# A change to a kernel

A Trainium2 kernel in raw Bass. Each change is traced through the code before it is run; then its result is given, and at the end why.

## The inputs

From the reference program:

~~~python
D_MODEL = 1024
BATCH = 1
SEQ = 1024
DEPTH = 2
SSD_HEADS = 8
SSD_HEAD_DIM = 64
SSD_GROUPS = 2
SSD_STATE = 128
SSD_CONV = 5
SSD_CHUNK = 128
SSD_INNER = SSD_HEADS * SSD_HEAD_DIM
SSD_XBC = SSD_INNER + 2 * SSD_GROUPS * SSD_STATE
GMLP_GROUPS = 4
GMLP_GROUP_DIM = 64
GMLP_WIDTH = GMLP_GROUPS * GMLP_GROUP_DIM
GMLP_CHUNK = 128
ATTN_HEADS = 4
ATTN_HEAD_DIM = 64
ATTN_WIDTH = ATTN_HEADS * ATTN_HEAD_DIM
ATTN_WINDOWS = (128, 512, 2048)
ATTN_DILATIONS = (1, 4, 16)
REL_BUCKETS = 32
REL_MAX_DISTANCE = 1024
MIX_WIDTH = SSD_INNER + GMLP_WIDTH + ATTN_WIDTH
IN_WIDTHS = (SSD_XBC, SSD_INNER, 2 * SSD_HEADS, GMLP_WIDTH, GMLP_WIDTH, ATTN_WIDTH, ATTN_WIDTH, ATTN_WIDTH)
IN_WIDTH = SSD_XBC + SSD_INNER + 2 * SSD_HEADS + 2 * GMLP_WIDTH + 3 * ATTN_WIDTH
FFN_DIM = 2816
FFN_CONV = 3
NORM_EPS = 1e-6
NEG_INF = -1e30
kernel_name = 'hybrid_ssd_gmlp_dilated_attn_encoder'
_drawn_inputs = setup_inputs
def setup_inputs(seed: int = 0) -> dict:
    key = jax.random.key(seed)
    ks = jax.random.split(key, 24)
    nrm = lambda k, shape, scale: jax.random.normal(k, shape, jnp.float32) * scale
    dt0 = jnp.exp(jax.random.uniform(ks[5], (DEPTH, 2, SSD_HEADS), jnp.float32,
                                     math.log(1e-3), math.log(1e-1)))
    return {
        'x': nrm(ks[0], (BATCH, SEQ, D_MODEL), 1.0),
        'mix_norm_gain': 1.0 + nrm(ks[1], (DEPTH, D_MODEL), 0.02),
        'w_in': nrm(ks[2], (DEPTH, D_MODEL, IN_WIDTH), D_MODEL ** -0.5),
        'ssd_conv_w': nrm(ks[3], (DEPTH, SSD_CONV, SSD_XBC), SSD_CONV ** -0.5),
        'ssd_conv_b': nrm(ks[4], (DEPTH, SSD_XBC), 0.02),
        'ssd_dt_bias': dt0 + jnp.log(-jnp.expm1(-dt0)),
        'ssd_a_log': jnp.log(jax.random.uniform(ks[6], (DEPTH, 2, SSD_HEADS), jnp.float32, 1.0, 16.0)),
        'ssd_d': 1.0 + nrm(ks[7], (DEPTH, SSD_HEADS), 0.02),
        'ssd_out_gain': 1.0 + nrm(ks[8], (DEPTH, SSD_INNER), 0.02),
        'gmlp_v_gain': 1.0 + nrm(ks[9], (DEPTH, GMLP_WIDTH), 0.02),
        'gmlp_w_s': nrm(ks[10], (DEPTH, GMLP_GROUPS, GMLP_CHUNK, GMLP_CHUNK), GMLP_CHUNK ** -0.5),
        'gmlp_b_s': 1.0 + nrm(ks[11], (DEPTH, GMLP_GROUPS, GMLP_CHUNK), 0.02),
        'attn_q_gain': 1.0 + nrm(ks[12], (DEPTH, ATTN_HEAD_DIM), 0.02),
        'attn_k_gain': 1.0 + nrm(ks[13], (DEPTH, ATTN_HEAD_DIM), 0.02),
        'rel_bias_table': nrm(ks[14], (REL_BUCKETS, ATTN_HEADS), 0.2),
        'w_out': nrm(ks[15], (DEPTH, MIX_WIDTH, D_MODEL), MIX_WIDTH ** -0.5),
        'ffn_norm_gain': 1.0 + nrm(ks[16], (DEPTH, D_MODEL), 0.02),
        'ffn_w_up': nrm(ks[17], (DEPTH, D_MODEL, 2 * FFN_DIM), D_MODEL ** -0.5),
        'ffn_conv_w': nrm(ks[18], (DEPTH, FFN_CONV, 2 * FFN_DIM), FFN_CONV ** -0.5),
        'ffn_conv_b': nrm(ks[19], (DEPTH, 2 * FFN_DIM), 0.02),
        'ffn_w_down': nrm(ks[20], (DEPTH, FFN_DIM, D_MODEL), FFN_DIM ** -0.5),
    }
def setup_inputs(seed=0):
    import zlib
    import numpy as np
    out = dict(_drawn_inputs(seed))
    spreads = {}
    factors = {'ssd_d': 7.777,
     'ssd_out_gain': 3.649,
     'gmlp_v_gain': 7.428,
     'gmlp_b_s': 7.479,
     'attn_q_gain': 8.0,
     'attn_k_gain': 8.0,
     'rel_bias_table': 4.821,
     'ffn_norm_gain': 3.344,
     'ffn_conv_b': 3.377}
    for name, (base, spread) in spreads.items():
        noise = np.random.default_rng([zlib.crc32(name.encode()), seed]).standard_normal(out[name].shape)
        drawn = base * np.exp(spread * noise) if base else spread * noise
        out[name] = __import__('jax').numpy.asarray(drawn.astype(out[name].dtype))
    for name, factor in factors.items():
        out[name] = (out[name] * factor).astype(out[name].dtype)
    return out
~~~

## The kernel

This version passes the check below. Parts that the changes do not touch are left out, as marked.

~~~python
import concourse.bass as bass
from concourse import mybir
from contextlib import ExitStack
import numpy as np
F32 = mybir.dt.float32
F32R = mybir.dt.float32r
ALU = mybir.AluOpType
ACT = mybir.ActivationFunctionType
AX = mybir.AxisListType
P = 128
DEPTH, SEQ, DM = 2, 1024, 1024
KT = DM // P
NT = SEQ // P
HALF = 512
HEADS, HD, GROUPS, STATE = 8, 64, 2, 128
INNER = HEADS * HD
XBC_T = (INNER + 2 * GROUPS * STATE) // P
CONV = 5
GG, GW = 4, 256
AH_, AD, AW = 4, 64, 256
FFN = 2816
FT = FFN // P
UC = 256
NG = FFN // UC
XBC_U = XBC_T * P // UC
QKV_U, TOK_U = 3, 4
# ... lines 27 to 29 left out
SLOTS = 2
EPS = 1e-6
NBUCK = 32
STEPS = NT * AH_
A_XBC = QKV_U * NT
A_TOK = A_XBC + 2 * XBC_T
A_UP = A_TOK + TOK_U * NT
A_FILLS = A_UP + 8 * NG
A_BANK = ([0, 1, 2, 5, 3, 4, 6, 0] + [(1, 2, 0)[i % 3] for i in range(2 * NT)]
          + [i % 2 for i in range(2 * XBC_T + TOK_U * NT)])
B_FILLS = 4 * OUT_U + 16 * NG
BF = 2 * KT
W_ORDER = [(dt, th) for dt in range(4) for th in range(2)] + [(dt, th) for th in range(2) for dt in range(4, KT)]
T_ORDER = [(dt, th) for th in range(2) for dt in range(KT)]
# ... lines 44 to 47 left out
    for i, (_, th) in enumerate(norm_order(n)):
        if th in seen:
# ... lines 50 to 70 left out
        self.eng, self.sem, self.per = eng, sem, per_pass
# ... lines 72 to 79 left out
def trunk(nc, xT, wst, params, consts, onehot, lnrow, table, outT):
    xspill = nc.dram_tensor("xspill", (P, KT, SEQ), F32, kind="Internal").ap()
    xbc_d = nc.dram_tensor("xbc_d", (NT, P, XBC_T, P), F32, kind="Internal").ap()
# ... lines 83 to 87 left out
    with ExitStack() as ctx:
        top = [-(-nc.sbuf_base // 32) * 32]
        def place(name, shape, at=None, dt=F32):
            size = 4 * int(np.prod(shape[1:]))
            if at is None:
                at = top[0]
                top[0] += -(-size // 32) * 32
            return nc.alloc_sbuf_tensor_at(name, shape, dt, offset=at)
        RAW = place("RAW", [P, 2, 1024])
        WH = place("WH", [P, SLOTS, 2048], dt=F32R)
# ... lines 98 to 115 stand in the diff
        EA = place("EA", [P, 16])
        VSS = place("VSS", [P, NT])
        VR = place("VR", [P, NT])
        YSS = place("YSS", [P, NT, 2])
# ... lines 120 to 125 stand in the diff
        QGN = place("QGN", [P, 1])
        ident, tri_f, tri_b, ones = (CST[:, i * P:(i + 1) * P] for i in range(4))
# ... lines 128 to 134 left out
        x_at = top[0]
        top[0] += KT * SEQ * 4
        X = place("X", [P, KT, SEQ], x_at)
# ... lines 138 to 143 stand in the diff
        SQ = place("SQ", [P, 4, HALF], u_at + 24576)
        HF = place("HF", [P, 4, HALF], u_at + 32768)
        ROW = place("ROW", [AH_, 2 * SEQ], u_at + 40992)
# ... lines 147 to 164 stand in the diff
        JUNK = place("JUNK", [P, GROUPS, 256], u_at + 16384)
# ... lines 166 to 172 stand in the diff
        CVG = place("CVG", [P, 2, SEQ], u_at + 24608)
        CVV = place("CVV", [P, 2, SEQ], u_at + 32800)
# ... lines 175 to 193 left out
        PS = ctx.enter_context(nc.psum_tensor("PS", [P, 8, HALF], F32))
        def sem(name):
            return ctx.enter_context(nc.semaphore(name))
# ... lines 197 to 201 left out
        a_full, a_free, b_full, b_free = sem("a_full"), sem("a_free"), sem("b_full"), sem("b_free")
# ... lines 203 to 207 left out
        wdt_ready, pad_zero = sem("wdt_ready"), sem("pad_zero")
# ... lines 209 to 212 left out
        gv_done, vinv_ready, vr_ready, v_step = sem("gv_done"), sem("vinv_ready"), sem("vr_ready"), sem("v_step")
        dtf_full, dtf_ready = sem("dtf_full"), sem("dtf_ready")
# ... lines 215 to 221 stand in the diff
            sem("ra_t_full"), sem("ra_bst"), sem("ra_xw"), sem("ra_s_full"), sem("ra_done"), sem("ra_step"))
        ast_ready, t_full, bst_ready, xs_ready = sem("ast_ready"), sem("t_full"), sem("bst_ready"), sem("xs_ready")
# ... lines 224 to 229 left out
        qsq_ready, qinv_ready, st_done = sem("qsq_ready"), sem("qinv_ready"), sem("st_done")
        qr_ready, qn_ready, qt_full, qt_ready, q_step = (
# ... lines 232 to 237 stand in the diff
        yn_ready, yt_full, yh_ready, yl_ready = sem("yn_ready"), sem("yt_full"), sem("yh_ready"), sem("yl_ready")
# ... lines 239 to 241 left out
        def settle(eng):
            eng.sem_inc(settled, 1)
        def bank(b, n=1):
            return PS[:, b, :] if n == 1 else PS[:, b:b + n, :].rearrange("p a b -> p (a b)")
        def half(th):
            return slice(th * HALF, (th + 1) * HALF)
        def own(h):
# ... lines 249 to 254 stand in the diff
                def unit(u):
                    for hf in range(2):
                        sp.wait_ge(w_ready, (l * UNITS + u) * 2 + hf + 1)
                        sp.dma_start(RAW[:, hf, :], wst[l * UNITS + u, hf]).then_inc(raw_full[hf], 16)
                if last - first == 1:
# ... lines 260 to 264 left out
            sp.dma_start(CST[:], consts[:, :]).then_inc(cst_in, 16)
            for i in range(4):
                k, th = slice(i % 2 * 4, i % 2 * 4 + 4), i // 2
                sp.dma_start(X[:, k, half(th)], xT[:, k, half(th)]).then_inc(x_in[i], 16)
            def toe(l, j):
                i, h = divmod(j, AH_)
                if j < 2:
                    sp.wait_ge(qt_full, l * 4 + 2)
                else:
                    sp.wait_ge(lg_ready, l * STEPS + j - 1)
# ... lines 275 to 277 left out
            def gates(l, c):
                sp.wait_ge(zg_used, l * NT + c + 1)
                sp.dma_start(ZG[:, c % 2], tok_d[0:4, :, c, :].rearrange("u p n -> p u n")
                             ).then_inc(zg_full[c % 2], 16)
            for l in range(DEPTH):
                if l == 0:
                    weights(l, 0, 4)
                    sp.wait_ge(row_sb, 1)
                    sp.dma_start(row_d[:, :], ROW[:]).then_inc(row_out, 16)
                    sp.wait_ge(row_out, 16)
# ... lines 288 to 291 left out
                    sp.wait_ge(toe_out, 16 * AH_)
# ... lines 293 to 301 left out
                for par in range(2):
                    sp.wait_ge(xbc_out[par], (l + 1) * 16 * (XBC_T // 2))
# ... lines 304 to 312 stand in the diff
                            settle(sp)
                        sp.wait_ge(av_done, (l + 1) * STEPS)
# ... lines 315 to 321 stand in the diff
                sp.wait_ge(yn_ready, (l + 1) * NT)
                sp.wait_ge(yt_full, 2 + (l + 1) * NT)
                sp.dma_start(X[:], xspill[:, :, :]).then_inc(x_back, 16)
                weights(l, 14, UNITS)
            sp.wait_ge(b_free, BF + 4 + DEPTH * B_FILLS)
            sp.dma_start(outT[:, :, :], X[:]).then_inc(y_out, 16)
            sp.wait_ge(y_out, 16)
        @block.gpsimd
        def _(pool):
            pool.sem_inc(w_ready, 2)
            with pool.Fori(0, DEPTH * UNITS // SLOTS) as r:
                for s in range(SLOTS):
                    for hf in range(2):
                        n = (r * SLOTS + s) * 2 + hf
                        pool.wait_ge(raw_full[hf], 16 * (r * SLOTS + s + 1))
                        if hf == 0:
                            pool.wait_ge(w_used, r * SLOTS + s + 1)
# ... lines 339 to 342 left out
                        nc.gpsimd.tensor_tensor(WL[:, s, hf * 1024:(hf + 1) * 1024], RAW[:, hf, :],
                                                hi.bitcast(F32), ALU.subtract).then_inc(w_ready, 1)
        @block.tensor
        def _(pe):
# ... lines 347 to 400 left out
            def tokens_part(s, t, k, b, release=False):
                tok, cols = slice(t * P, (t + 1) * P), slice(k * UC, (k + 1) * UC)
# ... lines 403 to 444 left out
            for l in range(DEPTH):
                a0, b0 = l * A_FILLS, l * B_FILLS
# ... lines 447 to 500 left out
                for f in range(2 * XBC_T):
                    if f in between:
                        between[f]()
                    u, (ct, th) = QKV_U + f // 4, divmod(f % 4, 2)
                    if f % 4 == 0:
                        unit_ready(l, u)
                    bank_ready(a0, A_XBC + f)
                    columns_tile(u, u % SLOTS, ct, th, A_BANK[A_XBC + f], f % 4 == 0).then_inc(a_full, 1)
# ... lines 509 to 520 stand in the diff
                    pe.wait_ge(pr_ready, sb + j + 1)
                    if sb + j:
                        pe.wait_ge(pta_ready, sb + j)
                        pe.wait_ge(ptd_ready, sb + j)
                    for t in range(NT):
                        last = nc.tensor.transpose(PS[:, 4 + t // 4, (t % 4) * P:(t % 4 + 1) * P],
                                                   LG[:, j % 2, t * P:(t + 1) * P], ident)
# ... lines 528 to 542 stand in the diff
                scores(0)
                for j in range(STEPS):
# ... lines 545 to 547 left out
                    tokens_tile(a0, A_TOK + j, u, t)
                    if j + 1 < STEPS:
                        scores(j + 1)
# ... lines 551 to 565 stand in the diff
                    pe.wait_ge(ra_bst, n + 1)
                    pe.wait_ge(ra_xw, n + 1)
                    if not first:
                        pe.wait_ge(ra_done, n)
                    for g in range(GROUPS):
                        last = nc.tensor.matmul(PS[:, 2 + 3 * par, g * 256:(g + 1) * 256],
# ... lines 572 to 589 stand in the diff
                    ra_state(i - 1, 1 - par)
# ... lines 591 to 593 left out
                def chunk_turn(i2, par):
# ... lines 595 to 615 left out
                def chunk(i2, par, end):
# ... lines 617 to 620 left out
                    for d in range(2):
                        for g in range(GROUPS):
                            cols = slice(g * 256, (g + 1) * 256)
# ... lines 624 to 635 left out
                    pe.sem_inc(xbs_used, 1)
# ... lines 637 to 639 left out
                    for g in range(GROUPS):
                        last = nc.tensor.matmul(PS[:, 7, g * 256:(g + 1) * 256], BC[:, 0, g, :],
# ... lines 642 to 648 stand in the diff
                        sums(n + 1, 1)
                    pe.wait_ge(xs_ready, n + 1)
                    pe.wait_ge(chunk_done, 1 + n)
                    for g in range(GROUPS):
                        pe.wait_ge(w_masked, 2 + n * 2 + g + 1)
                        for h in range(4):
                            e = g * 4 + h
# ... lines 656 to 662 stand in the diff
                for c in range(NT):
                    chunk(c // 2, c % 2, c == NT - 1)
                pe.wait_ge(yz_ready, 2 + (l + 1) * NT)
                for c in range(NT):
                    n, par = l * NT + c, c % 2
                    pe.wait_ge(yl_ready, 1 + n)
                    for k in (4, 5, 6, 7, 0, 1, 2, 3):
# ... lines 670 to 676 stand in the diff
                n = 2 * l + 1
                for i, (dt, th) in enumerate(W_ORDER):
                    u, ct = divmod(dt, 2)
                    s = (IN_U + u) % SLOTS
# ... lines 681 to 687 left out
                def up(g, unit, s, part):
                    columns_unit(l, unit, s, a0 + A_UP + g * 8 + part * 4, True)
                def down(g, unit, s, spread=False):
                    unit_ready(l, unit)
                    pe.wait_ge(act_ready, 1 + (l * NG + g) * 2 + 2)
                    n0 = b0 + 4 * OUT_U + g * 16
                    for i, (dt, th) in enumerate(T_ORDER):
                        if spread and i == 10:
                            norm_spread(2 * l + 2, 0)
                        if spread and i == 13:
                            norm_back(2 * l + 2, 0)
                        tok = half(th)
                        pe.wait_ge(b_free, BF + n0 + i + 1)
                        for k in range(2):
                            last = mm3(bank(4 + i % 4), wtile(s, k * 1024 + dt * P),
                                       (AHI[:, k, tok], ALO[:, k, tok]), k == 0, k == 1,
                                       w_used if i == k == 0 else None)
                        last.then_inc(b_full, 1)
# ... lines 706 to 718 stand in the diff
            A = nc.scalar.activation
            def squares(n, b_value, first, end):
                for i in range(first, end):
# ... lines 722 to 732 left out
                    A(to, X[:, dt, half(th)], ACT.Square).then_inc(sq_ready, 1)
            def root(n, th):
                act.wait_ge(inv_ready, 2 * n + th + 1)
                A(IR[:, th], MS[:, th], ACT.Sqrt).then_inc(rs_ready, 1)
            def high_norm(n, th, first, end):
                for k in range(first, end):
                    i = (2 * n + th) * KT + k
                    act.wait_ge(hf_ready, i + 1)
# ... lines 741 to 747 stand in the diff
                high_norm(0, 0, 0, 4)
# ... lines 749 to 787 left out
            for l in range(DEPTH):
                a0, b0 = l * A_FILLS, l * B_FILLS
# ... lines 790 to 827 left out
                def tap(ti):
# ... lines 829 to 833 left out
                    act.wait_ge(a_free, 4 + a0 + A_XBC + 2 * ti + 2)
                    if ti >= 2:
                        act.wait_ge(xbc_out[ti % 2], 16 * (l * (XBC_T // 2) + ti // 2))
# ... lines 837 to 839 left out
                def silu_out(ti):
                    act.wait_ge(conv_done, l * XBC_T + ti + 1)
                    A(CV[:, ti % 2, :], CV[:, ti % 2, :], ACT.Silu).then_inc(silu_done, 1)
                    act.wait_ge(silu_done, l * XBC_T + ti + 1)
                    act.dma_start(xbc_d[:, :, ti, :].rearrange("c p n -> p c n"),
                                  CV[:, ti % 2, :].rearrange("p (c n) -> p c n", c=NT)).then_inc(xbc_out[ti % 2], 16)
                def softplus():
# ... lines 847 to 850 left out
                    A(SPL[:], SPL[:], ACT.Ln, bias=1.0).then_inc(sp_ready, 1)
                def decays():
                    act.wait_ge(acs_ready, l + 1)
                    A(LDT[:], U[:], ACT.Ln)
                    A(EACS[:], ACS[:], ACT.Exp)
                    A(CDEC[:], CDEC[:], ACT.Exp)
                    step.then(A(DEC[:], DEC[:], ACT.Exp))
# ... lines 858 to 863 stand in the diff
                act.wait_ge(dtf_full, l + 1)
                A(DTF[:], PS[0:32, 2:4, :].rearrange("p a b -> p (a b)"), ACT.Copy).then_inc(dtf_ready, 1)
# ... lines 866 to 880 left out
                sb = l * STEPS
                def exps(j):
                    i, h = divmod(j, AH_)
                    act.wait_ge(lg_ready, sb + j + 1)
                    A(LG[:, j % 2, :], LG[:, j % 2, :], ACT.Exp, scale=-1.0, bias=MN[:, h:h + 1],
# ... lines 886 to 894 stand in the diff
                        if q < 2:
                            act.wait_ge(xbc_out[q], 16 * (l + 1) * (XBC_T // 2))
                        else:
                            act.wait_ge(tok_out[q % 2], 16 * (l * 4 + q // 2))
                    act.wait_ge(a_full, a0 + A_TOK + j + 1)
                    A(ST[:, q % 2, t, :], PS[:, A_BANK[A_TOK + j], 0:UC], ACT.Copy).then_inc(a_free, 1)
                def gate(q):
                    act.wait_ge(a_free, 4 + a0 + A_TOK + 4 * q + 4)
                    A(ST[:, q % 2], ST[:, q % 2], ACT.Silu if q < 4 else ACT.Gelu_apprx_tanh).then_inc(st_done, 1)
# ... lines 904 to 906 left out
                    if q >= 6:
                        for t in range(4):
# ... lines 909 to 911 left out
                            A(GSQ[:], ST[:, q % 2, t, :], ACT.Square, accum_out=VSS[:, n:n + 1]).then_inc(gv_done, 1)
# ... lines 913 to 921 stand in the diff
                        gate(j // 4)
                for i in range(NT):
                    n, par = l * NT + i, i % 2
                    act.wait_ge(ra_t_full, n + 1)
                    A(BSTA[:, par, :], PS[:, 1 + 3 * par, 0:GROUPS * STATE], ACT.Copy).then_inc(ra_bst, 1)
                    if i == 3:
                        act.wait_ge(vinv_ready, l + 1)
                        A(VR[:], VSS[:], ACT.Sqrt).then_inc(vr_ready, 1)
# ... lines 930 to 938 left out
                for c in range(NT):
                    n, par = l * NT + c, c % 2
                    act.wait_ge(ab_full, 1 + n * 4)
                    A(AST[:], DTA[:, c, :], ACT.Copy).then_inc(ast_ready, 1)
                    act.wait_ge(t_full, n + 1)
                    act.wait_ge(yz_ready, n + 1)
                    A(XS[:, par], bank(0), ACT.Copy).then_inc(xs_ready, 1)
# ... lines 946 to 971 left out
                with act.Fori(0, NG) as g:
                    n = l * NG + g
                    af = a0 + A_UP + g * 8
                    def take(x):
                        part, ct = divmod(x, 2)
                        act.wait_ge(f_conv, 1 + n * 4 + max(x - 1, 0))
                        for th in range(2):
                            f = 2 * x + th
                            act.wait_ge(a_full, af + f + 1)
                            A(FPAD[:, x % 2, 1 + th * HALF:1 + (th + 1) * HALF], bank(f % 4), ACT.Copy
                              ).then_inc(a_free, 1)
                        act.wait_ge(a_free, 4 + af + 2 * x + 2)
                        if part:
                            act.wait_ge(act_ready, 1 + n * 2)
                        at = PAR["ffn_conv"][0] + (part * FT + ct) * 4
                        A((CVG, CVV)[part][:, ct, :], FPAD[:, x % 2, 1:1 + SEQ], ACT.Identity,
                          scale=PARM[:, bass.ds(g * 8 + at + 1, 1)], bias=PARM[:, bass.ds(g * 8 + at + 3, 1)]
                          ).then_inc(f_tap, 1)
# ... lines 990 to 1006 left out
        def _(dve):
            TT, STT, TS = nc.vector.tensor_tensor, nc.vector.scalar_tensor_tensor, nc.vector.tensor_scalar
# ... lines 1009 to 1098 left out
            dve.sem_inc(xbs_used, 2)
            dve.sem_inc(zg_used, 2)
            for l in range(DEPTH):
                a0, b0 = l * A_FILLS, l * B_FILLS
                if l == 0:
                    first_norm()
                    dve.sem_inc(b_free, BF)
# ... lines 1106 to 1124 stand in the diff
                        h = f % 2 * 2 + x
                        dve.wait_ge(qh_ready, l * 2 * AH_ + 2 * f + x + 1)
                        STT(lo[own(h), h // 2, :], bank(6, 2)[own(h)], gain[own(h)],
                            hi[own(h), h, :].bitcast(F32), ALU.mult, ALU.subtract).then_inc(qt_ready, 1)
                step = Steps(dve, q_step, 4)
                step.begin(l)
                for m in range(2):
                    dve.wait_ge(qsq_ready, l * 2 + m + 1)
                    step.then(nc.vector.reduce_sum(QSS[:, m], JUNK8[:].rearrange("p t (h e) -> p (t h) e", e=AD), AX.X))
# ... lines 1134 to 1145 stand in the diff
                cstep.begin(l)
                def conv5(ti):
                    dve.wait_ge(tap_done, l * XBC_T + ti + 1)
                    for n, j in enumerate((0, 1, 3, 4)):
                        ins = STT(CV[:, ti % 2, :], PAD[:, ti % 2, j:j + SEQ],
# ... lines 1151 to 1160 left out
                TT(U[:], U[:], raw[:, :, 16:32], ALU.add).then_inc(u_ready, 1)
# ... lines 1162 to 1175 left out
                TT(DEC[:], tot, ACS[:], ALU.subtract).then_inc(acs_ready, 1)
# ... lines 1177 to 1180 left out
                TT(NACS[:], LDT[:], ACS[:], ALU.subtract).then_inc(ldt_ready, 1)
                for ti in range(3, XBC_T - 1):
                    conv5(ti)
                sb = l * STEPS
                def logits(j):
                    h = j % AH_
                    dve.wait_ge(s_full, sb + j + 1)
                    dve.wait_ge(toe_full[j % 2], 16 * (l * (STEPS // 2) + j // 2 + 1))
                    if j >= 2:
                        dve.wait_ge(pt_full, sb + j - 1)
                    else:
                        dve.wait_ge(conv_done, (l + 1) * XBC_T - 1 + j)
                    settle(dve)
                    nc.vector.tensor_tensor_reduce(
                        out=LG[:, j % 2, :], in0=bank(2, 2), in1=TOE[:, j % 2, :],
# ... lines 1196 to 1233 stand in the diff
                    dve.wait_ge(gv_done, (l + 1) * NT)
                    step.then(TS(VSS[:], VSS[:], 1.0 / GW, EPS, ALU.mult, ALU.add))
# ... lines 1236 to 1317 left out
                def normalise(c):
# ... lines 1319 to 1321 left out
                    for g in range(GROUPS):
                        cols = slice(g * 256, (g + 1) * 256)
# ... lines 1324 to 1326 left out
                def low_part(c):
                    dve.wait_ge(yh_ready, 1 + l * NT + c + 1)
                    cols = slice(c * P, (c + 1) * P)
                    TT(HL[:, :, cols], bank(2 * (c % 2), 2).rearrange("p (k n) -> p k n", k=KT),
                       HH[:, :, cols].bitcast(F32), ALU.subtract).then_inc(yl_ready, 1)
# ... lines 1332 to 1339 left out
                def add(i, n0, order=T_ORDER):
# ... lines 1341 to 1343 left out
                    TT(x, bank(4 + i % 4), x, ALU.add).then_inc(b_free, 1)
                dve.wait_ge(x_back, 16 * (l + 1))
                ffn_norm(2 * l + 1, lambda i: add(i, b0, W_ORDER))
                dve.wait_ge(h_ready, (2 * l + 2) * 2 * KT)
                for x in range(2):
# ... lines 1349 to 1355 stand in the diff
                    n = l * NG + g
# ... lines 1357 to 1412 left out
def weight_stream(w_in, w_out, w_up, w_down):
    def cols(w, a):
        return w[:, a:a + UC].reshape(2, 4, P, UC).transpose(0, 2, 1, 3).reshape(2, P, 1024)
    def rows(w, a):
# ... lines 1417 to 1420 left out
        after = dt0 + 16
# ... lines 1422 to 1463 left out
        par=parameters(i), consts=chip_constants(), onehot=onehot, lnrow=lnrow, table=i["rel_bias_table"])
# ... lines 1465 to 1472 left out
~~~

## The check

Each version is built for the chip and then run in the instruction-level simulator with its race detector on. The run must end, and the outputs must be finite and agree with the reference within bounds. A version can fail by a data race, a semaphore race, a deadlock, NaN or inf, wrong values, a read of memory that it has not written, or a refusal by the build. The simulator fills memory that was never written with NaN and refuses most reads of bytes that still belong to an earlier tile.

## Change 1, to the kernel above

~~~diff
--- before.py
+++ after.py
@@ -98,18 +98,20 @@
         WL = place("WL", [P, SLOTS, 2048], dt=F32R)
         PARM = place("PARM", [P, NPAR])
         CST = place("CST", [P, 4 * P])
-        GSQ = place("GSQ", [P, UC], top[0])
+        QSL = place("QSL", [P, AH_, P], top[0], F32R)
         WD = place("WD", [P, KT, 32], dt=F32R)
         U = place("U", [P, NT, 16])
+        LDT = place("LDT", [P, NT, 16])
+        VS = place("VS", [P, P], top[0])
+        DT = place("DT", [P, NT, 16])
+        GSQ = place("GSQ", [P, UC], top[0])
+        ACS = place("ACS", [P, NT, 16])
+        DEC = place("DEC", [P, NT, 16])
         MN = place("MN", [P, AH_], top[0])
         RSUM = place("RSUM", [P, 2, AH_], top[0] + 32)
         RC = place("RC", [P, AH_], top[0] + 64)
         SPL = place("SPL", [P, NT, 16])
-        LDT = place("LDT", [P, NT, 16])
-        DT = place("DT", [P, NT, 16])
         DTA = place("DTA", [P, NT, 16])
-        ACS = place("ACS", [P, NT, 16])
-        DEC = place("DEC", [P, NT, 16])
         EACS = place("EACS", [P, NT, 16])
         CDEC = place("CDEC", [P, NT, 16])
         WST = place("WST", [P, NT, 16])
@@ -120,6 +122,7 @@
         YR = place("YR", [P, NT, 2])
         MS = place("MS", [P, 2, 4], top[0])
         IR = place("IR", [P, 2, 4], top[0] + 32)
+        FOLD = place("FOLD", [P, AD], top[0])
         QSS = place("QSS", [P, 2, NT * AH_])
         TAB = place("TAB", [NBUCK, AH_], top[0])
         NACS = place("NACS", [P, NT, 16])
@@ -138,6 +141,7 @@
         KX = place("KX", [P, AH_, SEQ], x_at, F32R)
         QH = place("QH", [P, AH_, SEQ], x_at + 4 * AH_ * SEQ, F32R)
         YT = place("YT", [P, NT, INNER + GW], x_at)
+        YA = place("YA", [P, 2, SEQ], x_at + 4 * NT * (INNER + GW))
         u_at = top[0]
         assert u_at + 57376 <= nc.sbuf_top, (u_at + 57376, nc.sbuf_top)
         ACC = place("ACC", [P, SEQ], u_at + 16384)
@@ -147,18 +151,17 @@
         OH = place("OH", [NBUCK, 2 * SEQ], u_at + 49184)
         KN = place("KN", [P, NT, AW], u_at)
         QN = place("QN", [P, NT, AW], u_at + 8192)
-        V = place("V", [P, NT, AW], u_at + 16384)
-        JUNK8 = place("JUNK8", [P, NT, AW], u_at + 24576)
-        QL = place("QL", [P, 2, SEQ], u_at + 24576, F32R)
+        VX = place("VX", [P, NT, AH_, 2 * AD], u_at + 16384, F32R)
+        JUNK8 = place("JUNK8", [P, NT, AW], u_at + 32768)
         PAD = place("PAD", [P, 2, SEQ + 4], u_at + 32768)
         CV = place("CV", [P, 2, SEQ], u_at + 40992)
         DTF = place("DTF", [32, SEQ], u_at + 40992 + 4096)
         KL = place("KL", [P, 2, SEQ], u_at + 49184, F32R)
+        QL = place("QL", [P, 2, SEQ], u_at + 49184, F32R)
         TOE = place("TOE", [P, 2, SEQ], u_at)
-        PT = place("PT", [P, 2, NT, P], u_at + 8192)
+        PTX = place("PTX", [P, 2, NT, P], u_at + 8192, F32R)
         LG = place("LG", [P, 2, SEQ], u_at + 32768)
         ST = place("ST", [P, 2, 4, UC], u_at + 40992)
-        YA = place("YA", [P, NT, AW], u_at + 49184)
         SEG1 = place("SEG1", [P, 4, 4, P], u_at)
         YN = place("YN", [P, 2, INNER], u_at)
         ZG = place("ZG", [P, 2, 4, UC], u_at + 8192)
@@ -166,7 +169,8 @@
         IDR = place("IDR", [P, P], u_at + 18432, F32R)
         FAR = place("FAR", [P, 2, P], u_at + 18944, F32R)
         AST = place("AST", [P, 16], u_at + 19968)
-        XBS = place("XBS", [P, 2, XBC_T, P], u_at + 24576)
+        XBS = place("XBS", [P, 2, XBC_T, P], u_at + 49184)
+        XBR = place("XBR", [P, 2, XBC_T, P], u_at)
         AHI = place("AHI", [P, 2, SEQ], u_at, F32R)
         ALO = place("ALO", [P, 2, SEQ], u_at + 8192, F32R)
         FPAD = place("FPAD", [P, 2, SEQ + 2], u_at + 16384)
@@ -215,7 +219,7 @@
         dt_full, u_ready, sp_ready, dta_ready = sem("dt_full"), sem("u_ready"), sem("sp_ready"), sem("dta_ready")
         acs_full, acs_ready, dec_ready, wst_ready = sem("acs_full"), sem("acs_ready"), sem("dec_ready"), sem("wst_ready")
         sp_step, dt_step = sem("sp_step"), sem("dt_step")
-        xbs_full = [sem("xbs_full0"), sem("xbs_full1")]
+        xbs_full = [sem(f"xbs_full{i}") for i in range(4)]
         zg_full = [sem("zg_full0"), sem("zg_full1")]
         xbs_used, zg_used = sem("xbs_used"), sem("zg_used")
         ra_t_full, ra_bst, ra_xw, ra_s_full, ra_done, ra_step = (
@@ -232,6 +236,7 @@
             sem("qr_ready"), sem("qn_ready"), sem("qt_full"), sem("qt_ready"), sem("q_step"))
         toe_full = [sem("toe_full0"), sem("toe_full1")]
         qh_ready, kx_in, qx_in = sem("qh_ready"), sem("kx_in"), sem("qx_in")
+        vh_ready, qs_ready, vo_ready, fold_done = sem("vh_ready"), sem("qs_ready"), sem("vo_ready"), sem("fold_done")
         s_full, lg_ready, pr_ready = sem("s_full"), sem("lg_ready"), sem("pr_ready")
         pt_full, pta_ready, ptd_ready, av_done = sem("pt_full"), sem("pta_ready"), sem("ptd_ready"), sem("av_done")
         att_done, att_step = sem("att_done"), sem("att_step")
@@ -249,6 +254,8 @@
             return slice(AD * (h % 2), AD * (h % 2) + AD)
         def per_head(t, w=HD):
             return t.unsqueeze(2).to_broadcast((P, t.shape[1], w))
+        def back(i):
+            return XBS[:, i % 4] if i % 4 < 2 else XBR[:, i % 2]
         @block.sync
         def _(sp):
             def weights(l, first, last):
@@ -304,9 +311,12 @@
                     settle(sp)
                 sp.wait_ge(s_full, (l + 1) * STEPS)
                 for i in range(NT):
-                    sp.wait_ge(xbs_used, l * 2 * NT + i + 1)
-                    sp.dma_start(XBS[:, i % 2], xbc_d[NT - 1 - i]).then_inc(xbs_full[i % 2], 16)
-                    if i == 3:
+                    if i == 2:
+                        sp.wait_ge(lg_ready, (l + 1) * STEPS)
+                    if i >= 4:
+                        sp.wait_ge(xbs_used, l * 2 * NT + i - 1)
+                    sp.dma_start(back(i), xbc_d[NT - 1 - i]).then_inc(xbs_full[i % 4], 16)
+                    if i == 5:
                         weights(l, 13, 14)
                         for par in range(2):
                             sp.wait_ge(tok_out[par], (l + 1) * 16 * 4)
@@ -315,7 +325,7 @@
                         for c in range(2):
                             gates(l, c)
                 for c in range(NT):
-                    sp.wait_ge(xbs_used, l * 2 * NT + NT + c + 1)
+                    sp.wait_ge(xbs_used, l * 2 * NT + (NT + 1 + c if c >= 2 else 7 + c))
                     sp.dma_start(XBS[:, c % 2], xbc_d[c]).then_inc(xbs_full[c % 2], 16)
                     if c >= 2:
                         gates(l, c)
@@ -509,12 +519,13 @@
                 sb = l * STEPS
                 def scores(j):
                     i, h = divmod(j, AH_)
-                    rows, cols = own(h), slice(i * P, (i + 1) * P)
+                    cols = slice(i * P, (i + 1) * P)
                     if j:
                         pe.wait_ge(lg_ready, sb + j)
+                    pe.wait_ge(qs_ready, sb + j + 1)
                     for th in range(2):
                         nc.tensor.matmul(bank(2 + th), QH[:, h, cols], KX[:, h, half(th)], start=True, stop=False)
-                        last = nc.tensor.matmul(bank(2 + th), QL[rows, h // 2, cols], KX[rows, h, half(th)],
+                        last = nc.tensor.matmul(bank(2 + th), QSL[:, h, :], KX[:, h, half(th)],
                                                 start=False, stop=True)
                     last.then_inc(s_full, 1)
                 def turn(j):
@@ -528,15 +539,21 @@
                     last.then_inc(pt_full, 1)
                 def values(j):
                     i, h = divmod(j, AH_)
-                    if h == 0 and i >= 2:
-                        pe.wait_ge(att_done, l * NT + i - 1)
                     pe.wait_ge(pta_ready, sb + j + 1)
                     pe.wait_ge(ptd_ready, sb + j + 1)
+                    if sb + j:
+                        pe.wait_ge(vo_ready, sb + j)
                     for t in range(NT):
-                        last = nc.tensor.matmul(PS[:, 6 + i % 2, h * AD:(h + 1) * AD], PT[:, j % 2, t, :],
-                                                V[:, t, h * AD:(h + 1) * AD],
+                        last = nc.tensor.matmul(PS[:, 6, 0:2 * P], VX[:, t, h, :], PTX[:, :, t, :],
                                                 start=(t == 0), stop=(t == NT - 1))
                     last.then_inc(av_done, 1)
+                def fold_head(j):
+                    i, h = divmod(j, AH_)
+                    if h == 0 and l * NT + i:
+                        pe.wait_ge(att_done, l * NT + i)
+                    pe.wait_ge(vo_ready, sb + j + 1)
+                    nc.tensor.matmul(PS[:, 7, h * AD:(h + 1) * AD], VS[:], FOLD[:], start=True, stop=True
+                                     ).then_inc(fold_done, 1)
                 pe.wait_ge(qt_ready, (l + 1) * 2 * AH_)
                 pe.wait_ge(kx_in, 32 * (l + 1))
                 pe.wait_ge(qx_in, 32 * (l + 1))
@@ -551,15 +568,14 @@
                     turn(j)
                     if j:
                         values(j - 1)
+                    if j >= 2:
+                        fold_head(j - 2)
                 pe.wait_ge(a_full, a0 + A_UP)
                 pe.sem_inc(w_used, 1)
-                values(STEPS - 1)
-                pe.wait_ge(a_free, 4 + a0 + A_UP)
-                pe.wait_ge(lg_ready, sb + STEPS)
                 def ra_turn(i, par):
                     for j in range(6):
                         last = nc.tensor.transpose(PS[:, 3 * par + j // 4, (j % 4) * P:(j % 4 + 1) * P],
-                                                   XBS[:, par, j, :], ident)
+                                                   back(i)[:, j, :], ident)
                     last.then_inc(ra_t_full, 1)
                 def ra_state(i, par, first=False):
                     n = l * NT + i
@@ -572,18 +588,25 @@
                                                 BSTA[:, par, g * P:(g + 1) * P],
                                                 XWA[:, par, g * 256:(g + 1) * 256], start=True, stop=True)
                     last.then_inc(ra_s_full, 1)
-                pe.wait_ge(xbs_full[0], 16 * (l * NT + 1))
+                def tile_in(i):
+                    pe.wait_ge(xbs_full[i % 4], 16 * (l * (6 if i % 4 < 2 else 2) + i // 4 + 1))
+                pe.wait_ge(a_free, 4 + a0 + A_UP)
+                pe.wait_ge(lg_ready, sb + STEPS)
+                tile_in(0)
                 ra_turn(0, 0)
+                values(STEPS - 1)
+                fold_head(STEPS - 2)
                 pe.wait_ge(ra_t_full, l * NT + 1)
                 pe.sem_inc(xbs_used, 1)
-                pe.wait_ge(xbs_full[1], 16 * (l * NT + 1))
+                tile_in(1)
                 ra_turn(1, 1)
+                fold_head(STEPS - 1)
                 ra_state(0, 0, first=True)
                 pe.wait_ge(ra_t_full, l * NT + 2)
                 pe.sem_inc(xbs_used, 1)
                 for i in range(2, NT):
                     par = i % 2
-                    pe.wait_ge(xbs_full[par], 16 * (l * NT + i // 2 + 1))
+                    tile_in(i)
                     ra_turn(i, par)
                     pe.wait_ge(ra_t_full, l * NT + i + 1)
                     pe.sem_inc(xbs_used, 1)
@@ -642,7 +665,7 @@
                                                 XW[:, g * 256:(g + 1) * 256], start=True, stop=True)
                     last.then_inc(sf_full, 1)
                     if not end:
-                        pe.wait_ge(xbs_full[1 - par], 16 * (l * NT + NT // 2 + i2 + par + 1))
+                        pe.wait_ge(xbs_full[1 - par], 16 * (l * 6 + 2 + i2 + par + 1))
                         pe.wait_ge(bst_ready, n + 1)
                         chunk_turn(i2, 1 - par)
                         sums(n + 1, 0)
@@ -656,7 +679,7 @@
                             last = nc.tensor.matmul(PS[:, 4, e * HD:(e + 1) * HD], SEG[par][:, 2 * g, h, :],
                                                     XS[:, par, e * HD:(e + 1) * HD], start=True, stop=True)
                     last.then_inc(yd_full, 1)
-                pe.wait_ge(xbs_full[0], 16 * (l * NT + NT // 2 + 1))
+                pe.wait_ge(xbs_full[0], 16 * (l * 6 + 2 + 1))
                 chunk_turn(0, 0)
                 sums(l * NT, 0)
                 sums(l * NT, 1)
@@ -670,7 +693,7 @@
                         if k == 0:
                             pe.wait_ge(yn_ready, n + 1)
                         cols = slice(k * P, (k + 1) * P)
-                        tile = YN[:, par, cols] if k < 4 else YT[:, c, cols] if k < 6 else YA[:, c, (k - 6) * P:(k - 5) * P]
+                        tile = YN[:, par, cols] if k < 4 else YT[:, c, cols] if k < 6 else YA[:, k - 6, c * P:(c + 1) * P]
                         last = nc.tensor.transpose(PS[:, 2 * par + k // 4, (k % 4) * P:(k % 4 + 1) * P], tile, ident)
                     last.then_inc(yt_full, 1)
                 pe.wait_ge(yl_ready, 2 + (l + 1) * NT)
@@ -706,13 +729,11 @@
                 f0 = IN_U + OUT_U
                 first_unit(l, f0, f0 % SLOTS, a0 + A_UP, 2 * l + 1)
                 up(0, f0 + 1, (f0 + 1) % SLOTS, 1)
-                settle(pe)
-                with pe.Fori(0, NG // 2) as gi:
-                    for odd in range(2):
-                        g, first = gi * 2 + (1 + odd), f0 + 2 + odd * 3
-                        up(g, gi * 6 + first, first % SLOTS, 0)
-                        down(g - 1, gi * 6 + (first + 1), (first + 1) % SLOTS)
-                        up(g, gi * 6 + (first + 2), first % SLOTS, 1)
+                for g in range(1, NG):
+                    u = f0 + 3 * g - 1
+                    up(g, u, u % SLOTS, 0)
+                    down(g - 1, u + 1, (u + 1) % SLOTS)
+                    up(g, u + 2, u % SLOTS, 1)
                 down(NG - 1, UNITS - 1, (UNITS - 1) % SLOTS, l + 1 < DEPTH)
         @block.scalar
         def _(act):
@@ -741,7 +762,12 @@
                     A(HH[:, k, half(th)], HF[:, i % 4, :], ACT.Copy).then_inc(hh_ready, 1)
             def token_out(l, f):
                 act.wait_ge(a_full, l * A_FILLS + f + 1)
-                A((KN, QN, V)[f // NT][:, f % NT, :], PS[:, A_BANK[f], 0:AW], ACT.Copy).then_inc(a_free, 1)
+                m, t = divmod(f, NT)
+                if m < 2:
+                    A((KN, QN)[m][:, t, :], PS[:, A_BANK[f], 0:AW], ACT.Copy).then_inc(a_free, 1)
+                else:
+                    A(VX[:, t, :, 0:AD], PS[:, A_BANK[f], 0:AW].rearrange("p (h e) -> p h e", h=AH_), ACT.Copy
+                      ).then_inc(vh_ready, 1)
             def first_norm():
                 squares(0, 0, 0, 8)
                 root(0, 0)
@@ -858,6 +884,7 @@
                     act.sem_inc(dec_ready, 1)
                 step = Steps(act, sp_step, 3)
                 step.begin(l)
+                act.wait_ge(a_free, 4 + a0 + A_XBC)
                 keys_low()
                 heads_high(2)
                 act.wait_ge(row_out, 16)
@@ -886,9 +913,9 @@
                       accum_out=RSUM[:, i % 2, h:h + 1]).then_inc(pr_ready, 1)
                 def evac(j):
                     act.wait_ge(pt_full, sb + j + 1)
-                    if j >= 2:
-                        act.wait_ge(av_done, sb + j - 1)
-                    A(PT[:, j % 2, 0:4, :].rearrange("p a b -> p (a b)"), bank(4), ACT.Copy).then_inc(pta_ready, 1)
+                    if j:
+                        act.wait_ge(av_done, sb + j)
+                    A(PTX[:, 0].rearrange("p a b -> p (a b)"), bank(4, 2), ACT.Copy).then_inc(pta_ready, 1)
                 def dense_out(j):
                     q, t = divmod(j, 4)
                     if t == 0:
@@ -913,9 +940,9 @@
                 exps(0)
                 for j in range(STEPS):
                     dense_out(j)
-                    evac(j)
                     if j + 1 < STEPS:
                         exps(j + 1)
+                    evac(j)
                     if j == 0:
                         silu_out(7)
                     if j % 4 == 3:
@@ -1106,19 +1133,18 @@
                 dve.wait_ge(h_ready, (2 * l + 1) * 2 * KT)
                 w_dt = par_("w_dt").rearrange("p (k e) -> p k e", k=KT)
                 nc.vector.tensor_copy(WD[:, :, 0:16], w_dt).then_inc(pad_zero, 1)
-                dve.wait_ge(pad_zero, 5 * l + 1)
+                dve.wait_ge(pad_zero, 6 * l + 1)
                 TT(WD[:, :, 16:32], w_dt, WD[:, :, 0:16].bitcast(F32), ALU.subtract).then_inc(wdt_ready, 1)
                 TS(QGN[:], par_("q_gain"), -(AD ** -0.5), None, ALU.mult)
-                for x in range(2):
-                    nc.vector.memset(PAD[:, x, 0:2], 0.0)
-                    last = nc.vector.memset(PAD[:, x, SEQ + 2:SEQ + 4], 0.0)
-                last.then_inc(pad_zero, 1)
-                dve.wait_ge(pad_zero, 5 * l + 2)
                 if l == 0:
                     dve.wait_ge(row_ps, 1)
                     dve.wait_ge(oh_in, 48)
                     STT(ROW[:], PS[0:AH_, 4:8, :].rearrange("p a b -> p (a b)"), -1.0, ROW[:], ALU.mult, ALU.add
                         ).then_inc(row_sb, 1)
+                def value_low(t):
+                    dve.wait_ge(vh_ready, l * NT + t + 1)
+                    TT(VX[:, t, :, AD:2 * AD], PS[:, A_BANK[2 * NT + t], 0:AW].rearrange("p (h e) -> p h e", h=AH_),
+                       VX[:, t, :, 0:AD].bitcast(F32), ALU.subtract).then_inc(a_free, 1)
                 def heads_low(f):
                     lo, hi, gain = ((KL, KX, par_("k_gain")), (QL, QH, QGN))[f // 2]
                     for x in range(2):
@@ -1134,12 +1160,24 @@
                     step.then(TS(QSS[:, m], QSS[:, m], 1.0 / AD, EPS, ALU.mult, ALU.add))
                     nc.vector.reciprocal(QSS[:, m], QSS[:, m]).then_inc(qinv_ready, 1)
                     if m:
+                        value_low(0)
                         heads_low(0)
+                        for t in range(1, 4):
+                            value_low(t)
                     dve.wait_ge(qr_ready, l * 2 + m + 1)
                     q = (KN, QN)[m][:].rearrange("p t (h e) -> p (t h) e", e=AD)
                     TT(q, q, QSS[:, m].unsqueeze(2).to_broadcast((P, NT * AH_, AD)), ALU.mult).then_inc(qn_ready, 1)
                 step.end()
+                value_low(4)
                 heads_low(1)
+                for t in range(5, NT):
+                    value_low(t)
+                for x in range(2):
+                    nc.vector.memset(PAD[:, x, 0:2], 0.0)
+                    last = nc.vector.memset(PAD[:, x, SEQ + 2:SEQ + 4], 0.0)
+                last.then_inc(pad_zero, 1)
+                dve.wait_ge(pad_zero, 6 * l + 2)
+                dve.wait_ge(kx_in, 32 * (l + 1))
                 heads_low(2)
                 heads_low(3)
                 cstep = Steps(dve, conv_step, 3 * XBC_T)
@@ -1196,38 +1234,56 @@
                         scale=1.0, scalar=3e38, op0=ALU.add, op1=ALU.min,
                         accum_out=MN[:, h:h + 1]).then_inc(lg_ready, 1)
                 def evac(j):
-                    dve.wait_ge(pt_full, sb + j + 1)
-                    if j >= 2:
-                        dve.wait_ge(av_done, sb + j - 1)
-                    nc.vector.tensor_copy(PT[:, j % 2, 4:8, :].rearrange("p a b -> p (a b)"), bank(5)
-                                          ).then_inc(ptd_ready, 1)
+                    dve.wait_ge(pta_ready, sb + j + 1)
+                    TT(PTX[:, 1].rearrange("p a b -> p (a b)"), bank(4, 2),
+                       PTX[:, 0].rearrange("p a b -> p (a b)").bitcast(F32), ALU.subtract).then_inc(ptd_ready, 1)
+                def low_query(j):
+                    i, h = divmod(j, AH_)
+                    nc.vector.tensor_copy(QSL[own(h), h, :], QL[own(h), h // 2, i * P:(i + 1) * P]
+                                          ).then_inc(qs_ready, 1)
+                def summed(j):
+                    dve.wait_ge(av_done, sb + j + 1)
+                    if sb + j:
+                        dve.wait_ge(fold_done, sb + j)
+                    nc.vector.reduce_sum(VS[:], PS[:, 6, 0:2 * P].rearrange("p (a q) -> p q a", a=2), AX.X
+                                         ).then_inc(vo_ready, 1)
                 def take(i):
                     n = l * NT + i
                     step.begin(n)
-                    dve.wait_ge(av_done, (n + 1) * AH_)
+                    dve.wait_ge(fold_done, (n + 1) * AH_)
                     if n:
                         dve.wait_ge(att_done, n)
                     step.then(nc.vector.reciprocal(RC[:], RSUM[:, i % 2]))
                     step.end()
-                    TT(YA[:, i, :].rearrange("p (h e) -> p h e", h=AH_),
-                       PS[:, 6 + i % 2, 0:AW].rearrange("p (h e) -> p h e", h=AH_), per_head(RC[:]), ALU.mult
+                    TT(YA[:, :, i * P:(i + 1) * P].rearrange("p f (x e) -> p f x e", x=2),
+                       PS[:, 7, 0:AW].rearrange("p (f x e) -> p f x e", f=2, x=2),
+                       RC[:].rearrange("p (f x) -> p f x", f=2).unsqueeze(3).to_broadcast((P, 2, 2, AD)), ALU.mult
                        ).then_inc(att_done, 1)
+                TT(FOLD[:], ident[:, 0:AD], ident[:, AD:2 * AD], ALU.add)
+                nc.vector.memset(QSL[:].bitcast(F32), 0.0).then_inc(pad_zero, 1)
+                dve.wait_ge(pad_zero, 6 * l + 3)
+                for j in range(AH_):
+                    low_query(j)
                 logits(0)
                 conv5(7)
                 cstep.end()
-                dve.wait_ge(kx_in, 32 * (l + 1))
                 step = Steps(dve, att_step, 1)
                 for j in range(STEPS):
                     if j + 1 < STEPS:
                         logits(j + 1)
+                    if j + AH_ < STEPS:
+                        low_query(j + AH_)
+                    if j:
+                        summed(j - 1)
+                    if j >= 5 and (j - 2) % AH_ == 3:
+                        take((j - 2) // AH_)
                     evac(j)
-                    if j and j % AH_ == 0:
-                        take(j // AH_ - 1)
+                summed(STEPS - 1)
                 dve.wait_ge(a_free, 4 + a0 + A_UP)
                 nc.vector.memset(BW[:, NT, :], 0.0).then_inc(pad_zero, 1)
                 nc.vector.memset(CURF[:], 0.0).then_inc(pad_zero, 1)
                 take(NT - 1)
-                dve.wait_ge(pad_zero, 5 * l + 4)
+                dve.wait_ge(pad_zero, 6 * l + 5)
                 def gate_sums():
                     step = Steps(dve, v_step, 1)
                     step.begin(l)
@@ -1349,7 +1405,7 @@
                     nc.vector.memset(FPAD[:, x, 0:1], 0.0)
                     last = nc.vector.memset(FPAD[:, x, SEQ + 1:SEQ + 2], 0.0)
                 last.then_inc(pad_zero, 1)
-                dve.wait_ge(pad_zero, 5 * l + 5)
+                dve.wait_ge(pad_zero, 6 * l + 6)
                 step = Steps(dve, f_step, 6)
                 def conv(g, x):
                     part, ct = divmod(x, 2)
~~~

### Trace

**Step 1. The hunks, in order.**
- Placement: QSL (2048 B) goes over WD/U/LDT, VS over DT, GSQ over ACS/DEC, FOLD over QSS. YA moves into the X area, VX replaces V, and JUNK8, QL and XBS move. PTX replaces PT, and XBR is new.
- Semaphores: four `xbs_full`, plus `vh_ready`, `qs_ready`, `vo_ready`, `fold_done`. `back(i)` is new.
- SP: reverse tiles use four slots, with new `xbs_used` counts.
- PE: `scores` uses QSL. `values` writes bank 6, N=256. `fold_head` writes bank 7. `ra_turn(0)` precedes `values(31)`. `xbs_full` counts change, YA is indexed anew, and the FFN loop is unrolled.
- ACT: value tiles go to VX with `vh_ready`. There is a new `a_free` wait. `evac` fills PTX[:,0] and follows `exps(j+1)`.
- DVE: `value_low`, a later PAD memset, an early `kx_in` wait, `low_query`, `summed`, a new `evac` and `take`, and `pad_zero` by sixes.

**Step 2. Small overlays.** WD 1024 + U 512 + LDT 512 = 2048 B, exactly QSL. VS is 512 B, as is DT. GSQ is 1024 B, ACS plus DEC. FOLD is 256 B, as is QSS. Is QSL zeroed too early? The memset follows `TT(NACS[:], LDT[:], ACS[:], ...)` on DVE, and ACT's `A(LDT[:], U[:], ACT.Ln)` feeds that. QSS was last read by the DVE multiplies before `value_low(4)`. Later readers of ACS, DEC or DT, if any, would be in left-out lines. The printed readers all precede attention.

**Step 3. The u area.** VX is 8·4·128·4 = 16384 B, at 16384..32768. JUNK8 is 32768..40960, inside PAD's range. Can ACT fill PAD while DVE still reduces JUNK8? ACT now waits `a_free, 4 + a0 + A_XBC`, whose last eight increments are `value_low`, issued after both reductions. The PAD edge memsets also follow them on DVE. JUNK8 over HF needs all of h finished; squares of KN need token tile 7, so it is. QL shares KL's 49184..57376, and DVE waits `kx_in, 32 * (l + 1)` before `heads_low(2)`.

**Step 4. Does that wait lock up?** ACT runs `keys_low()` after its `a_free` wait. DVE reaches `value_low(7)` without needing anything ACT does after it, as far as printed. `keys_low` and the `kx_in` DMA are left out. If that DMA needs only K's heads, the wait is met.

**Step 5. Value banks.** Fills 16..23 use banks 0,1,2,0,1,2,0,1. Fill 19 needs `value_low(0)`, fill 20 needs `value_low(1)`, and fill 23 needs `value_low(4)`. DVE does v0, heads_low(0), v1..3, v4, heads_low(1), v5..7. This works if PE transposes pair 0 after fill 19 and pair 1 after fill 23, or earlier; those PE lines are left out. Counting: `a_free` gets ACT's 16, then DVE's 8 (each behind `vh_ready`, hence behind ACT's 16), then ACT's later ones behind the new wait. The two engines' increments never mix. ACT's read of a bank precedes DVE's through `vh_ready`.

**Step 6. Scores.** QSL holds q-low on own(h) rows and zero elsewhere, so the K=128 product adds zero times KX's other rows, which PE has awaited by `kx_in`. `qs_ready` gets 4 + 28 = 32 per layer, and PE waits sb+j+1. Is slot h overwritten early? At j, `logits(j+1)` has waited for s_full sb+j+2, so scores(j) ended before `low_query(j+4)`.

**Step 7. Values arithmetic.** lhsT is [key, 128] = V high|low and rhs is [key, 2·128] = P high|low. The output is [128, 256], 1 KiB of bank 6. `summed` adds the two P parts. FOLD[p,e] = I[p,e] + I[p,64+e], so VSᵀ·FOLD is [query, 64], high plus low. The complete product results. Each DVE instruction has one PSUM tensor input.

**Step 8. Attention pipeline, first trip.** j=0: PE does scores(1), turn(0). DVE does logits(0), conv5(7), logits(1), evac(0). ACT does exps(0), dense_out(0), exps(1) (needs lg 2, given), evac(0), which gives `pta_ready`; DVE's evac follows. ACT and DVE read banks 4,5 one after the other, and turn(1) waits for both.

**Step 9. Middle trip, j=5.** PE does scores(6), turn(5), values(4) (vo 4 from DVE's j=4), fold_head(3). DVE does logits(6), summed(4) (av 5, fold 4), take(0) (fold 4), evac(5). ACT evac(5) wants av_done 5, given. At j=6, fold_head(4) waits att_done 1, given at 5. PTX single-buffered: ACT writes after values(j-1), and DVE writes after ACT. RSUM slot 0 is rewritten by exps(8), which needs DVE's trip 7, after take(0).

**Step 10. Last trip.** fold_head(29) is at j=31. Then ra_turn(0), values(31) (vo 31), fold_head(30), ra_turn(1), fold_head(31). summed(31) needs av 32 and fold 31, both ahead of fold_head(31) in PE order. take runs at 5, 9, ..., 29 for i=0..6, then take(7).
Banks: ra_turn(0) writes 0,1 after a_free is complete. ra_turn(1) writes 3,4 after lg 32 and, through values(31), pta and ptd 32.

**Step 11. The moved ra_turn(0).** ACT's BSTA copy may now run before values(31) finishes. If BSTA lay in VX or PTX this would race. BSTA's placement is left out, so nothing printed shows an overlap. XWA, BW and CURF follow summed(31) on DVE, which waited av 32.

**Step 12. YA over QH.** YA[:, f, i·128] is at x_at+24576+4096f+512i. QH[:, 2+f, i·128] has the same address. take(i) writes after fold of head 4i+3, so scores(4i+2) and (4i+3) have read those very columns. YT ends at x_at+24576, below YA. The transposes read `YA[:, k - 6, c * P:...]`, heads 2(k-6) and +1: a match.

**Step 13. Tile slots.** XBS takes QL's bytes after s_full 32, and every low_query precedes that. XBR takes TOE's bytes after lg 32. i=4 waits l·16+3 = base 2 + one used. Forward c=0 waits 7 (tile 4 used), c=1 waits 8 (tile 5), c=2 waits 11 (8 reverse plus chunk 0). `xbs_full` slots 0,1 fill 2+4 = 6 times a layer and slots 2,3 twice. Waits l·6+i//4+1 and l·6+2+c//2+1 agree. SEG1 and YN over XBR come after PE's reverse tiles if fed by forward sums; the writers are left out.
At i=5 SP waits for tok_out and av_done, neither of which needs tile 6.

**Step 14. pad_zero and the FFN.** WD, PAD, QSL, BW, CURF and FPAD make six. Waits at +1, +2, +3, +5, +6 fit. Unrolled: g=1 gives f0+2, g=10 gives f0+29 with down at +30 and up at +31. The old unit gi·6+f0+2+3·odd equals f0+3g−1, and slot parities agree.

**Step 15. Legality.** The memset through `.bitcast(F32)` into an F32R tile, and a rhs of [128,2,128] against a [128,256] output, are the unusual forms. The Trainium skill does not say either is refused. fold_head pairs F32 with F32, and separate `start=True` matmuls in bank 7 never accumulate, so clearing bits there harms nothing.

**Step 16. Weighing.** No printed line yields a fault. Remaining risks are PE's left-out order around the value tiles (deadlock), BSTA's place (race) and late uses of ACS or DT. The riskiest new access is YA written over QH during attention, closed by `dve.wait_ge(fold_done, (n + 1) * AH_)`. The forecast is that the version should pass.

Verdict before the run: it passes the check (chance of passing: 80 in 100).

### Result

The version passed the check. It also gave the right result on a Trainium2 chip.

## Why change 1 passed

A near version failed with a data race:

~~~text
RaceCondition: Single-core race (core 0)
WRITE(XBS_115) without proper synchronization with prior op WRITE(XBS_115) that updates xbs_full0 to 16, but this WRITE only waited on xbs_full0 >= 0. Both are SDMA packets (numbered per (queue, engine) ring, over the whole run, in the order their producers registered them): prior is packets on HWDGE queue of SP (qSPDynamicHW) engines 0,1,2,3,4,5,6,7,8,9,10,11,12,13,14,15 (#68 on engine 0); current is packets on HWDGE queue of SP (qSPDynamicHW) engines 0,1,2,3,4,5,6,7,8,9,10,11,12,13,14,15 (#72 on engine 0): same ring (engine 0), but no packet from #68 up to (not including) #72 carries DMB or  [cut]
[cut]
~~~

From that version to this one:

~~~diff
--- before.py
+++ after.py
@@ -315,5 +315,5 @@
                         sp.wait_ge(lg_ready, (l + 1) * STEPS)
                     if i >= 4:
-                        sp.wait_ge(xbs_used, l * 2 * NT + i - 3)
+                        sp.wait_ge(xbs_used, l * 2 * NT + i - 1)
                     sp.dma_start(back(i), xbc_d[NT - 1 - i]).then_inc(xbs_full[i % 4], 16)
                     if i == 5:
@@ -326,5 +326,5 @@
                             gates(l, c)
                 for c in range(NT):
-                    sp.wait_ge(xbs_used, l * 2 * NT + (NT - 1 + c if c >= 2 else 5 + c))
+                    sp.wait_ge(xbs_used, l * 2 * NT + (NT + 1 + c if c >= 2 else 7 + c))
                     sp.dma_start(XBS[:, c % 2], xbc_d[c]).then_inc(xbs_full[c % 2], 16)
                     if c >= 2:
~~~

The riskiest spot is the refill of a reverse tile slot. There are four slots, `back(i)`, so tile 4 lands in the `XBS` half that tile 0 held. `xbs_used` starts at 2 from `dve.sem_inc(xbs_used, 2)`, and PE adds one per tile after its `ra_t_full` wait. `sp.wait_ge(xbs_used, l * 2 * NT + i - 1)` asks 3 at i=4 in layer 0: the base plus tile 0 transposed. PE reached that only after `tile_in(0)` saw `xbs_full[0]` at 16, so the earlier DMA has landed too. Layer 1 asks 19 against a base of 18.

The near version asked `i - 3`, which is 1 at i=4, already met by the base of 2. SP could issue the second write with nothing ordering it after the first. The message says so: a second write of `XBS` against the one that raised `xbs_full0` to 16, having waited only for 0. That is most likely tiles 0 and 4.

Its forward wait was short by two as well: 5 for c=0, where 7 means tile 4 is used, and 9 for c=2, where 11 means chunk 0 is used. That the forward part races by itself was not run. The deciding rule is in the DMA skill page and the message: two DMAs on one queue that write the same bytes are not ordered, so the second needs a semaphore wait.

The trace in hindsight. The forecast was right. Step 13 decided it: "i=4 waits l·16+3 = base 2 + one used", with 7, 8 and 11 for the forward tiles, and the `xbs_full` counts of 6 and 2 per layer. All recount correctly. It did not spell out that `tile_in` also proves the earlier DMA landed. Steps 4 and 5 leaned on the left-out PE order and `kx_in` DMA, step 11 on the place of BSTA, and step 2 and step 13 on unseen readers and writers of ACS, SEG1 and YN. The pass settles these doubts for this version, and the chip run gave the right result. Step 15's unusual operand forms are accepted by the build.

To carry over. When a DMA buffer ring grows deeper, recount each refill wait from the semaphore's starting value: it must be unreachable until the slot's previous tile has been consumed.
